# A change to a kernel

A Trainium2 kernel in raw Bass. Each change is traced through the code before it is run; then its result is given, and at the end why.

## The inputs

From the reference program:

~~~python
D_MODEL = 1024
BATCH = 1
SEQ = 128
DEPTH = 1
DEC_BATCH = 1
DEC_SEQ = 512
PAST_LEN = 256
GRID_W = 64
N_HEADS = 8
KV_HEADS = 2
Q_PER_KV = N_HEADS // KV_HEADS
HEAD_DIM = 64
ATTN_WIDTH = N_HEADS * HEAD_DIM
KV_WIDTH = KV_HEADS * HEAD_DIM
Q_BLOCK = 128
ROPE_THETA = 10000.0
ROPE_PAIRS = HEAD_DIM // 4
R_HEADS = 8
R_HEAD_DIM = 64
R_WIDTH = R_HEADS * R_HEAD_DIM
DECAY_RANK = 64
ICLR_RANK = 64
GATE_RANK = 128
R_IN_WIDTH = 3 * R_WIDTH + DECAY_RANK + ICLR_RANK + GATE_RANK
IN_WIDTH = ATTN_WIDTH + 2 * KV_WIDTH + R_IN_WIDTH + 2 * D_MODEL
D_FF = 2816
N_MOD = 6
NORM_EPS = 1e-6
GN_EPS = 64e-5
DECAY_OFFSET = 0.5
kernel_name = "hybrid_dit_attn_rwkv7_prefix_step"
~~~

The reference program's inputs, by name, type and shape:

~~~text
x_prompt: float32 [1, 128, 1024]
x_sample: float32 [1, 512, 1024]
cache_k: float32 [1, 1, 2, 256, 64]
cache_v: float32 [1, 1, 2, 256, 64]
state_rwkv: float32 [1, 1, 2, 8, 64, 64]
c: float32 [1, 1024]
c_ctx: float32 [1024]
w_ada: float32 [1, 1024, 6144]
b_ada: float32 [1, 6144]
norm1_g: float32 [1, 1024]
w_in: float32 [1, 1024, 4608]
q_norm_g: float32 [1, 64]
k_norm_g: float32 [1, 64]
rwkv_conv: float32 [1, 3, 1792]
rwkv_w0: float32 [1, 2, 512]
rwkv_w2: float32 [1, 2, 64, 512]
rwkv_a0: float32 [1, 2, 512]
rwkv_a2: float32 [1, 2, 64, 512]
rwkv_g2: float32 [1, 128, 512]
rwkv_k_k: float32 [1, 512]
rwkv_k_a: float32 [1, 512]
rwkv_r_k: float32 [1, 8, 64]
rwkv_ln_g: float32 [1, 512]
rwkv_ln_b: float32 [1, 512]
w_attn_br: float32 [1, 512, 1024]
w_rwkv_br: float32 [1, 512, 1024]
w_out: float32 [1, 1024, 1024]
norm2_g: float32 [1, 1024]
ffn_up: float32 [1, 1024, 5632]
ffn_conv: float32 [1, 3, 5632]
ffn_down: float32 [1, 2816, 1024]
final_norm_g: float32 [1024]
~~~

## The kernel

This version passes the check below. Parts that the changes do not touch are left out, as marked.

~~~python
from contextlib import ExitStack
import numpy as np
import concourse.bass as bass
from concourse import mybir
ALU = mybir.AluOpType
ACT = mybir.ActivationFunctionType
F32 = mybir.dt.float32
F32R = mybir.dt.float32r
I32 = mybir.dt.int32
AX = mybir.AxisListType.X
ds = bass.ds
P = 128
# ... lines 13 to 23 left out
NBLK_U, NBLK_Q, NBLK_G = 7, 3, 8
BLK_BR = NBLK_U + NBLK_Q + NBLK_G
# ... lines 26 to 106 left out
        self.before, self.per = self.n + 0, per
# ... lines 108 to 112 left out
def build(nc, io):
# ... lines 114 to 246 left out
    def temporaries(it):
        out = []
        for j in range(9):
            if it:
                spot[0] = early_tb + 4 * T * j if j < 6 else last_tb if j == 8 else late_tb + (4 * ESIZE + 31) // 32 * 32 * (j - 6)
            elif j == 0:
# ... lines 253 to 361 left out
    barrier = sem("phase_over")
    u_st = [sem(f"u_stored{s}") for s in range(2)]
    g_st = [sem(f"gates_stored{s}") for s in range(2)]
# ... lines 365 to 388 left out
    dv_e = [sem(f"epilogue_vector{s}") for s in range(2)]
    ac_e = [sem(f"epilogue_scalar{s}") for s in range(2)]
    ln_done, ex_done = sem("variance_log"), [sem(f"decays_ready{s}") for s in range(2)]
    rwo_done, kf_done, b_made = sem("rwkv_out"), sem("key_factor"), sem("kk_times_rate")
# ... lines 393 to 406 left out
    def phase_over(eng, n):
        eng.drain().then_inc(barrier, 1)
        eng.wait_ge(barrier, 4 * n)
# ... lines 410 to 428 left out
        COUNT[id(names)] = {stage: n + 1 for n, stage in enumerate(in_order(names))}
    def at_stage(names, it, g, name):
        count = COUNT[id(names)]
        return it * len(count) + count[g, name]
    def tile_of(g, d):
        return NT - 1 if g == 0 else g - 1 if d == 0 else NG - 1 - g
    def chunk_of(g, d, q):
        return 2 * tile_of(g, d) + (q if d == 0 else 1 - q)
    def head_ticks(z):
        return range(4 + 26 * z // 12, 4 + 26 * (z + 1) // 12)
    def row_buffer(n):
        at = 1024 * ((n + 1) % 3)
        return psf[:, at:at + 768]
    def place_of(g, d):
        return d if tile_of(g, 0) <= tile_of(g, 1) else 1 - d
    def columns_of(s, first, second, n=1):
        return ex[s][:, first:second + 1:second - first].unsqueeze(2).broadcast_to([P, 2, CH])
    @block.sync
    def _(sp):
        sp.dma_start(par[:, :], par_d).then_inc(par_ld, 16)
        turn = CC["blk"]
        sp.dma_start(con[:, 0:turn], con_d[:, 0:turn]).then_inc(sel_ld, 16)
        sp.dma_start(xT[:, :, :], x_d).then_inc(x_ld, 16)
        for n in range(ADA_EARLY):
            sp.dma_start(adaw[n][:, :, :], wada_d[n]).then_inc(ada_ld[n], 16)
        for s in range(2):
            sp.dma_start(raw[s][:, :], wblk_d[s]).then_inc(w_ld[s], 16)
        sp.dma_start(con[:, turn:], con_d[:, turn:]).then_inc(con_ld, 16)
        with sp.Fori(1, BLK_BR // 2) as i:
            for s in range(2):
                sp.wait_ge(hi_done, 2 * i + s - 1)
                sp.wait_ge(lo_done, 2 * i + s - 1)
                sp.dma_start(raw[s][:, :], wblk_d[2 * i + s]).then_inc(w_ld[s], 16)
        sp.wait_ge(tile_done, 2 * BLK_BR)
        sp.wait_ge(qa_st[0], 16)
        sp.wait_ge(qa_st[1], 32)
        sp.dma_start(qa_used[:, :], qa_s).then_inc(qa_ld, 16)
        sp.dma_start(qc[:, :, :], qc_s).then_inc(qa_ld, 16)
        for p in range(2):
            sp.dma_start(q2f[p][0:64], qa_s[0:64, 3072 + 2048 * p:5120 + 2048 * p].rearrange("p (j n) -> p j n", j=4))\
                .then_inc(q2_ld, 16)
        u_of = u_s.rearrange("(j h) p n -> h p j n", j=3)
        for it in range(2):
            for s in range(2):
                sp.wait_ge(dv_g[s], at_stage(DV_ST, it, 0, "S1"))
                sp.dma_start(ns_d[2 * it + s], stf[s][:, :, :]).then_inc(ns_st[s], 16)
            if it == 0:
                for s in range(2):
                    sp.wait_ge(rwo_done, s + 1)
# ... lines 478 to 484 stand in the diff
        def next_raw(b):
            sp.wait_ge(hi_done, b - 1)
            sp.wait_ge(lo_done, b - 1)
            sp.dma_start(raw[b % 2][:, :], wblk_d[b]).then_inc(w_ld[b % 2], 16)
        def next_ada(n):
            if n == 5:
                sp.wait_ge(b_lo, 8)
                sp.wait_ge(tile_done, 2 * BLK_OUT)
            elif n > 5:
                sp.wait_ge(ada_done, n - 1)
            sp.dma_start(adl[n % 2][:, :, :], wada_d[n]).then_inc(ada_ld[n % 2], 16)
        sp.wait_ge(rwo_done, 4)
        next_ada(4)
        for b in range(BLK_BR + 2, BLK_OUT + 2):
            next_raw(b)
        next_ada(5)
        next_ada(6)
        next_ada(7)
        for n in range(8, 12):
            next_raw(BLK_OUT + n - 6)
            next_ada(n)
        with sp.Fori(BLK_UP // 2 + 1, NBLK // 2) as i:
            for s in range(2):
                sp.wait_ge(hi_done, 2 * i + s - 1)
                sp.wait_ge(lo_done, 2 * i + s - 1)
                sp.dma_start(raw[s][:, :], wblk_d[2 * i + s]).then_inc(w_ld[s], 16)
        for s in range(2):
            sp.wait_ge(hi_done, NBLK - 1 + s)
            sp.wait_ge(lo_done, NBLK - 1 + s)
            sp.dma_start(raw[s][:, 0:512], wdn_d[s]).then_inc(wd_ld[s], 16)
        with sp.Fori(1, FF) as i:
            for s in range(2):
                sp.wait_ge(d_hi, 2 * i + s - 1)
                sp.wait_ge(d_lo, 2 * i + s - 1)
                sp.dma_start(raw[s][:, 0:512], wdn_d[2 * i + s]).then_inc(wd_ld[s], 16)
        for k in range(KD):
            sp.wait_ge(yo_done, k + 1)
            sp.dma_start(y_d[k], yout[k][:, :]).then_inc(y_st[k % 2], 16)
        for s in range(2):
            sp.wait_ge(y_st[s], 16 * KD // 2)
            sp.wait_ge(ns_st[s], 32)
    @block.gpsimd
    def _(gp):
        phase_over(gp, 1)
        for kv in range(2):
            gp.dma_start(k2[:, kv, 512:768], ck_d[kv]).then_inc(cache_ld, 16)
        gp.dma_start(vo[:, 4:6, :, 64:128], cv_d.rearrange("p t (g n) -> p t g n", g=2)).then_inc(cache_ld, 16)
        for a in (0, 128):
            gp.memset(vo[:, :, :, a:a + 64].rearrange("p t g n -> p (t g) n"), 1.0).then_inc(ones_set, 1)
        for i in range(6):
            for s in range(2):
                gp.wait_ge(conv_done, 2 * i + s + 1)
                gp.dma_start(u_s[2 * i + s], uout[s][:, :]).then_inc(u_st[s], 16)
        gp.wait_ge(qst_done, 5)
        gp.dma_start(qa_s[:, 0:QK], qa_made[:, 0:QK]).then_inc(qa_st[0], 16)
        gp.dma_start(nk_d, qkv[:, 4, C0:C0 + CTX]).then_inc(kv_st, 16)
        gp.dma_start(nv_d, qkv[:, 5, C0:C0 + CTX]).then_inc(kv_st, 16)
        gp.dma_start(qc_s, qkv[:, 0:4, C0:C0 + CTX]).then_inc(qa_st[1], 16)
        gp.wait_ge(vt_copied, 1)
        gp.wait_ge(cache_ld, 48)
        gp.wait_ge(ones_set, 2)
        gp.dma_start(qa_s[:, QK:QA], qa_made[:, QK:QA]).then_inc(qa_st[1], 16)
        gp.wait_ge(kv_st, 32)
        gp.wait_ge(qa_st[0], 16)
        for s in range(2):
            gp.wait_ge(u_st[s], 16 * 6)
        gp.wait_ge(qa_st[1], 32)
        u_of = u_s.rearrange("(j h) p n -> h p j n", j=3)
        for s in range(2):
            gp.dma_start(hpw[s][:, :], hpw_d[s]).then_inc(rw_ld[0][s], 16)
            gp.dma_start(uc[s][:, :, :], u_of[s]).then_inc(rw_ld[0][s], 16)
        def presets(it, groups=range(NG)):
            for g, name, s in paired(PO_ST):
                if g not in groups:
                    continue
                if g >= 2:
                    gp.wait_ge(pe_g[s], at_stage(PE_ST, it, g - 2, "U1"))
                gp.tensor_copy(rm[s][g % 2][:, :, :, :].rearrange("p d q n -> p (d q) n"),
                               i64.unsqueeze(1).broadcast_to([P, 4, CH])).then_inc(po_g[s], 1)
        for i in range(NBLK_G):
            for s in range(2):
                if i == NBLK_G - 1 and s == 1:
                    gp.wait_ge(tile_done, 2 * BLK_BR)
                    presets(0, (0,))
                gp.wait_ge(tile_evac, 2 * i + s + 2 * (NBLK_U + NBLK_Q) + 3)
                gp.dma_start(gate_s[i, :, s, :], gout[s][:, :]).then_inc(g_st[s], 16)
        presets(0, range(1, NG))
        for s in range(2):
            gp.wait_ge(po_g[s], len(COUNT[id(PO_ST)]))
        for p in range(2):
            gp.memset(q2f[p][64:128], 0.0).then_inc(q2_zero, 1)
        gp.wait_ge(q2_zero, 2)
# ... lines 577 to 583 stand in the diff
        for x in (bhi, blo):
            for k in range(4):
                for a, n in ((0, 1), (L0 + LAT, 1), (C0 + CTX, 2)):
                    gp.memset(x[k][:, a:a + n].bitcast(F32), 0.0).then_inc(pads_set, 1)
        gp.wait_ge(pads_set, 24)
        presets(1)
        gp.wait_ge(b_lo, 4)
        gp.wait_ge(pe_g[0], at_stage(PE_ST, 1, NG - 1, "Y1"))
        for f in range(KD):
            if f >= 2:
                gp.wait_ge(mf_done, f - 1)
            gp.dma_start(gld[f % 2][:, :, :], gate_s[f]).then_inc(gl_ld[f % 2], 16)
        gp.wait_ge(tile_done, 2 * BLK_OUT)
        gp.wait_ge(mf_done, KD)
        gp.wait_ge(m_lo, KD)
        gp.dma_start(x1[:, :, :], x_d).then_inc(x1_ld, 16)
    @block.tensor
    def _(pe):
        def dense_tile(s, j, ks, xh, xl, outs, width, stop=True):
            for n, k in enumerate(ks):
                hi = whi[s][:, k * width + j * P:k * width + j * P + P]
                lo = wlo[s][:, k * width + j * P:k * width + j * P + P]
                first, last = n == 0, n == len(ks) - 1
                for w, x in ((hi, xl[n]), (lo, xh[n]), (hi, xh[n])):
                    for o, v in zip(outs, halves(x)):
                        mm = pe.matmul(o, w, v, start=first, stop=last and w is hi and x is xh[n])
                    first = False
            return mm
        def dense_block(b, s, xh, xl, then=None):
            for j in range(2):
                if j == 0:
                    pe.wait_ge(lo_done, b + 1)
                    pe.wait_ge(hi_done, b + 1)
                pe.wait_ge(tile_evac, 2 * b + j + 1)
                dense_tile(s, j, range(KD), xh, xl, out_halves(2 * j), 256).then_inc(tile_done, 1)
                if then:
                    then(j)
        def dense_first(b, rows, xh, xl):
            pe.wait_ge(lo_done, b + 1)
            pe.wait_ge(hi_done, b + 1)
            for k in range(KD):
                pe.wait_ge(h_done, rows + k + 1)
                for j in range(2):
                    hi = whi[b % 2][:, k * 256 + j * P:k * 256 + j * P + P]
                    lo = wlo[b % 2][:, k * 256 + j * P:k * 256 + j * P + P]
                    for q, (w, x) in enumerate(((hi, xl[k]), (lo, xh[k]), (hi, xh[k]))):
                        for o, v in zip(out_halves(2 * j), halves(x)):
                            mm = pe.matmul(o, w, v, start=k == 0 and q == 0, stop=k == KD - 1 and q == 2)
                    if k == KD - 1:
# ... lines 633 to 672 left out
        phase_over(pe, 1)
# ... lines 674 to 695 left out
        def chunk_stage(it, g, name, s):
# ... lines 697 to 709 left out
            if name in ("KB", "KA"):
                if g == 0:
                    pe.wait_ge(dv_prep, 10 * it + 10)
                elif name == "KA":
# ... lines 714 to 723 left out
            elif name == "TR":
# ... lines 725 to 734 left out
            elif name[0] == "H":
# ... lines 736 to 742 left out
            elif name[0] == "G":
# ... lines 744 to 753 left out
            elif name[0] == "P":
                if q == 0:
# ... lines 756 to 758 left out
                    elif g > 1:
# ... lines 760 to 770 left out
            elif name[0] == "U":
# ... lines 772 to 777 left out
            elif name[0] == "S":
# ... lines 779 to 790 left out
                if q == 0 and g > 0:
                    if g - 1 in ADDED:
                        dv("Y1", g - 1)
                    else:
                        ac("Y1", g - 1)
                for d in range(2):
                    c = chunk_of(g, d, q)
                    out = bank(b3, CH, P * place_of(g, d) + CH * (c % 2))
                    for r in half:
                        pe.matmul(out[r], vt64[s][r, c, :], akm[s][g % 2][r, d, q, 1, :], start=True, stop=False)
                    for r in half:
                        mm = pe.matmul(out[r], uw[s][r, d, :], abm[s][g % 2][r, d, q, 1, :], start=False, stop=first)
                    if not first:
                        for r in half:
                            mm = pe.matmul(out[r], state(q)[r, d, :], ar[s][r, d, c, 1, :], start=False, stop=True)
            mm.then_inc(pe_g[s], 1)
        def ac_turned(it, s):
            pe.wait_ge(vt_turned[s], it + 1)
        def turn_values(it, s):
            for c in range(NC):
                for h in range(2):
                    r = slice(64 * h, 64 * h + 64)
                    mm = pe.matmul(bank(4 * s + 2 if it else 4 + 2 * s, CH, CH * c)[r], uc[s][r, 2, CH * c:CH * c + CH], ident[r, r], start=True,
                                   stop=True)
            mm.then_inc(pe_vt[s], 1)
        def chunks(it):
            for s in range(2):
                if it:
                    turn_values(it, s)
                else:
                    pe.wait_ge(vt_turned[s], 1)
            for g, name, s in paired(PE_ST):
                if it == 0 and g == 0 and s == 0 and name in ("KB", "TR"):
                    pe.wait_ge(tile_evac, 2 * BLK_BR + (1 if name == "KB" else 2))
                chunk_stage(it, g, name, s)
            for j in range(4):
                for s in range(2):
                    if j == 0:
                        pe.wait_ge(dv_g[s], at_stage(DV_ST, it, NG - 1, "Y1"))
                        b, w, x = 0, blk1, ep[s][0]
                    elif j == 1:
                        pe.wait_ge(ac_e[s], 2 * it + 1)
                        b, w, x = 2, blk1, ep[s][2][:, :]
                    elif j == 2:
                        pe.wait_ge(dv_e[s], 3 * it + 2)
                        b, w, x = 0, blk1, ep[s][3][:, :]
                    else:
                        pe.wait_ge(ln_done, 2 * it + s + 1)
                        b, w, x = 2, gcur[s][:, :], gdT[:, :]
# ... lines 840 to 848 stand in the diff
            dense_block(b, b % 2, hhi, hlo, lambda j: between_u_tiles(2 * (b - NBLK_Q) + j))
        def prepare_product(it, n):
            tb = tbs[it]
            pe.wait_ge(prep_read, 10 * it + n + 1 + it)
            if n < 2:
                pe.wait_ge(ac_prep, 8 * it + n + 1)
                w, x = blk1, tb[8 * n][:, :]
            else:
                s = (n - 2) // 4
                pe.wait_ge(rw_ld[it][s], 32)
                pe.wait_ge(low_done, 1)
                d, low = (n - 2) % 4 // 2, n % 2
                rows = slice(64 * low, 64 * low + 64)
                w, x = wcur[s][rows, d, :], wdad[rows, :]
            at = 3072 if it else 2048 + 1024 * (n % 2)
            pe.matmul(psf[:, at:at + 512], w, x[:, 0:512], start=True, stop=True)
            pe.matmul(psf[:, at + 512:at + T], w, x[:, 512:T], start=True, stop=True).then_inc(pe_prep, 1)
        def between_gates(t):
            if t == 14:
                pe.wait_ge(prep_read, 12)
                for s in range(2):
                    turn_values(0, s)
            if t == 3:
                for s in range(2):
                    prepare_product(0, s)
            elif t % 2 == 0 and 4 <= t < 12:
                for j in range(2):
                    prepare_product(0, t - 2 + j)
# ... lines 877 to 883 stand in the diff
            if 2 <= i < 4:
                prepare_product(1, i - 2)
            elif 0 <= e < 4 and k in (0, 2):
                if i == 4:
                    pe.wait_ge(lse_rows, 4)
                prepare_product(1, 2 + 2 * e + k // 2)
        def row_scores(n):
# ... lines 891 to 896 stand in the diff
                pe.matmul(out, q, kst_u[:, 0, u // 2, keys], start=True, stop=False)
                mm = pe.matmul(out, q2[h % 2][:, u, qt * P:qt * P + P], kst_u[:, 1, u // 2, keys], start=False, stop=True)
            mm.then_inc(row_s_done, 1)
        def lse_turn(half, b):
            pe.wait_ge(lse_done, half + 1)
            for qt in range(4):
# ... lines 903 to 908 stand in the diff
                    mm = pe.matmul(bank(6 + p, P, P * j), qc[rows, j, :], k2c_u[rows, j // 2, :], start=True, stop=True)
            mm.then_inc(c_rows_done, 1)
        def key_scores(u, c):
            for p in range(2):
                m = 12 * u + 2 * c + p
                if m < 4:
                    pe.wait_ge(rexp_done, 30 if m < 2 else 31)
                else:
                    pe.wait_ge(exp_done, m - 1)
                if c == 0:
                    pe.wait_ge(lse_rows, 2 * u + p + 1)
                out = bank(m % 4)
                pe.matmul(out, kst_u[:, 0, u // 2, c * P:c * P + P], qst_u[p][:, u, :], start=True, stop=False)
                pe.matmul(out, kst_u[:, 1, u // 2, c * P:c * P + P], q2[p][:, u, :], start=False, stop=True)\
                    .then_inc(st_done, 1)
        def context_scores():
            for p in range(2):
                pe.wait_ge(diag_done, 1 + p)
                pe.matmul(bank(6 + p), onesr[:, :].bitcast(F32), cdiag[p].rearrange("p t n -> p (t n)"), start=True, stop=False)
                rows = slice(64 * p, 64 * p + 64)
                for j in range(4):
                    mm = pe.matmul(bank(6 + p, P, P * j), k2c_u[rows, j // 2, :], qc[rows, j, :], start=False, stop=j == 3)
                mm.then_inc(st_done, 1)
        def values(u, c):
            if c == 0:
                if u == 0:
                    pe.wait_ge(rexp_done, 32)
                elif u == 1:
                    pe.wait_ge(lse_rows, 8)
                else:
                    pe.wait_ge(o_copied, u)
            pe.wait_ge(exp_done, 2 + 12 * u + 2 * c + 2)
            for p in range(2):
                mm = pe.matmul(bank(4 + u % 2)[64 * p:64 * p + 64], vo_u[:, c, u // 2, 64:128], pt[p][:, c, :], start=c == 0,
                               stop=c == 5)
            mm.then_inc(pv_done, 1)
        def context_values():
            pe.wait_ge(exp_done, 2)
            for b, a in ((6, 64), (7, 0)):
                for g in range(2):
                    for p in range(2):
                        mm = pe.matmul(bank(b, 256, 256 * g)[64 * p:64 * p + 64], vo_u[:, 6, g, a:a + 64],
                                       pt[p][:, 5, 256 * g:256 * g + 256], start=True, stop=True)
            mm.then_inc(pv_done, 1)
        pe.wait_ge(q2_ld, 32)
        pe.wait_ge(q2_zero, 2)
        for n in range(32):
            row_scores(n)
            if n == 2:
                context_rows()
            if n == 5:
                context_scores()
            if n == 9:
                context_values()
            if n == 17:
                pe.wait_ge(o_copied, 1)
                between_heads(2)
            if n == 20:
                between_heads(3)
            if n == 26:
                pe.wait_ge(prep_read, 14)
                lse_turn(0, 6)
        for z in range(12):
            for c in range(2 * z % 6, 2 * z % 6 + 2):
                key_scores(z // 3, c)
            if z == 2:
                lse_turn(1, 5)
            for i in head_ticks(z):
                between_heads(i)
            if z:
                for c in range(2 * (z - 1) % 6, 2 * (z - 1) % 6 + 2):
# ... lines 980 to 986 stand in the diff
        def rwkv_half(b, j):
            dense_tile(b % 2, j, range(4, 8), bhi[4:8], blo[4:8], out_halves(4 * j + 2), 256).then_inc(tile_done, 1)
        pe.wait_ge(b_lo, 4)
        pe.wait_ge(pads_set, 24)
        pe.wait_ge(lo_done, BLK_BR + 1)
        pe.wait_ge(hi_done, BLK_BR + 1)
        for j in range(2):
            pe.wait_ge(dv_e[j], 6)
            attention_half(BLK_BR, j)
        pe.wait_ge(b_lo, 8)
        for j in range(2):
            pe.wait_ge(rwo_done, 3 + j)
            rwkv_half(BLK_BR, j)
        for b in range(BLK_BR + 1, BLK_OUT):
            pe.wait_ge(lo_done, b + 1)
            pe.wait_ge(hi_done, b + 1)
            for j in range(2):
                pe.wait_ge(tile_evac, 2 * b + j + 1)
                attention_half(b, j)
                rwkv_half(b, j)
        def out_first():
            pe.wait_ge(lo_done, BLK_OUT + 1)
            pe.wait_ge(hi_done, BLK_OUT + 1)
            pe.wait_ge(tile_evac, 2 * BLK_OUT + 1)
            for k in range(KD):
                if k == KD - 1:
                    pe.wait_ge(tile_evac, 2 * BLK_OUT + 2)
                    ada_late(4)
                pe.wait_ge(m_lo, k + 1)
                hi, lo = (w[BLK_OUT % 2][:, k * 256:k * 256 + P] for w in (whi, wlo))
                for q, (w, x) in enumerate(((hi, mlo[k]), (lo, mhi[k]), (hi, mhi[k]))):
                    for o, v in zip(out_halves(0), halves(x)):
                        mm = pe.matmul(o, w, v, start=k == 0 and q == 0, stop=k == KD - 1 and q == 2)
            mm.then_inc(tile_done, 1)
        def between_out(t):
            if t == 0:
                ada_late(5)
                ada_turn(4)
                ada_turn(5)
            else:
                if t < 6:
                    ada_late(t + 5)
                if 1 < t < 6:
                    ada_turn(t + 4)
                x1_squares(t - 1)
        out_first()
        between_out(0)
        pe.wait_ge(tile_evac, 2 * BLK_OUT + 2)
        dense_tile(BLK_OUT % 2, 1, range(KD), mhi, mlo, out_halves(2), 256).then_inc(tile_done, 1)
# ... lines 1036 to 1082 left out
    def _(ac):
# ... lines 1084 to 1139 left out
        phase_over(ac, 1)
# ... lines 1141 to 1171 left out
        for t in range(NU):
# ... lines 1173 to 1178 left out
            elif t < 8:
                q_squares((t + 1) // 2)
            elif t == 12:
# ... lines 1182 to 1200 left out
        def prep_tanh(it, e, j):
# ... lines 1202 to 1204 left out
            elif e:
# ... lines 1206 to 1229 left out
        for b in range(NBLK_U + NBLK_Q, BLK_BR):
            if b + 1 < BLK_BR:
                next_hi(b + 1, (b + 1) % 2)
            for j in range(2):
# ... lines 1234 to 1236 left out
                if f >= 1:
                    ac.wait_ge(g_st[j], 16 * f)
# ... lines 1239 to 1241 left out
                elif t == 2:
                    key_squares(0)
                elif t == 3:
# ... lines 1245 to 1248 left out
                elif 4 <= t < 12 and t % 2 == 0:
# ... lines 1250 to 1252 left out
                elif 4 <= t < 12:
                    prep_decays(0, t // 2 - 2)
                elif t == 14:
# ... lines 1256 to 1261 left out
            ac.activation(bhi[k], of, ACT.Copy).then_inc(b_hi, 1)
        def between_stages(g, name):
            if name in ("H2", "H4") and 1 <= g <= 3:
                k = 2 * g - 2 + (name == "H4")
                if k < 4:
                    attention_hi(k)
                else:
                    ac.wait_ge(b_ld[k - 4], 16)
                    rwkv_hi(k, staged[k - 4])
            if g == NG - 1 and name in ("U0", "U1"):
                q = int(name[1])
                if q == 0:
                    ac.wait_ge(w_ld[0], 8 * BLK_BR + 16)
                cols = slice(4 * P * 2 * q, 4 * P * 2 * q + 4 * P * 2)
                ac.activation(whi[0][:, cols], raw[0][:, cols], ACT.Copy).then_inc((half_hi, hi_done)[q], 1)
        def chunks(it):
            if it:
                values_turned(1)
            for g, name, s in paired(AC_ST):
                b0, b1, b2, b3 = range(4 * s, 4 * s + 4)
                ac.wait_ge(pe_g[s], at_stage(PE_ST, it, g, name))
                if name[0] == "H":
                    ins = ac.activation(hm[s][:, :, :, :].rearrange("p d q n -> p (d q n)"), bank(b1, 4 * CH), ACT.Copy)
                elif name[0] in "PU":
                    dst, at = (pw[s], 0) if name[0] == "P" else (uw[s], P)
                    ins = ac.activation(dst[:, :, :].rearrange("p d n -> p (d n)"), bank(b2, P, at), ACT.Copy)
                elif name == "TR":
                    ins = ac.activation(bkt[s][g % 2][:, :, :, :, :].rearrange("p d q b n -> p (d q b n)"), bank(b2), ACT.Copy)
                elif g == 0:
                    ins = ac.activation(ysum[s][:, NT - 1, :], bank(b3, P, P * place_of(g, 0)), ACT.Copy)
                else:
                    t0, t1 = sorted((tile_of(g, 0), tile_of(g, 1)))
                    ins = ac.activation(ysum[s][:, t0:t1 + 1:t1 - t0, :], bank(b3, 2 * P).rearrange("p (d n) -> p d n", d=2), ACT.Copy)
                ins.then_inc(ac_g[s], 1)
                if it and s:
                    between_stages(g, name)
            for s in range(2):
                ac.wait_ge(dv_e[s], 3 * it + 1)
                ac.activation(ep[s][2][:, :], ep[s][1][:, :], ACT.Square).then_inc(ac_e[s], 1)
            ac.activation(scrap[:, :], onesr[:, 0:1].bitcast(F32), ACT.Ln)
            for s in range(2):
                at = (4 * s + 2) * 512
                ac.wait_ge(pe_e[s], 4 * it + 2)
                ac.activation(ep[s][2][:, :], psf[:, at:at + T], ACT.Ln, scale=1.0 / 64, bias=GN_EPS).then_inc(ln_done, 1)
            for s in range(2):
                ac.wait_ge(ln_done, 2 * it + s + 1)
                ac.activation(ep[s][2][:, :], ep[s][2][:, :], ACT.Exp, scale=-0.5).then_inc(ac_e[s], 1)
            for s in range(2):
                ac.wait_ge(rwo_done, 2 * it + s + 1)
# ... lines 1311 to 1317 stand in the diff
            elif 2 <= i < 4:
                key_norm_log(1, i - 2)
            elif i == 4:
                for s in range(2):
                    key_norm(1, s)
            elif i >= 5:
                e, k = (i - 5) // 6, (i - 5) % 6
                if e < 4 and k in (0, 2):
                    prep_tanh(1, e, k // 2)
                if e < 4 and k == 2:
                    key_factor(1, e)
                if e < 4 and k == 4:
                    prep_decays(1, e)
        def row_exponentials(n):
            out = row_buffer(n)
            ac.wait_ge(max_done, n + 1)
            ac.activation(out, out, ACT.Exp, bias=nmax[:, n:n + 1], accum_out=den[:, n:n + 1]).then_inc(rexp_done, 1)
        def denominator_logs(half):
            ac.wait_ge(rexp_done, 16 * half + 16)
            ac.activation(lnd[:, 16 * half:16 * half + 16], den[:, 16 * half:16 * half + 16], ACT.Ln).then_inc(lnd_done, 1)
        for n in range(32):
            row_exponentials(n)
            if n == 7:
                for p in range(2):
                    ac.wait_ge(st_done, 1 + p)
                    ac.activation(pt[p][:, 5, :], bank(6 + p), ACT.Exp).then_inc(exp_done, 1)
            if n == 11:
                between_heads(1)
            if n == 21:
                ac.wait_ge(prep_read, 13)
                ac.activation(tbs[1][1][:, :], tbs[1][1][:, :], ACT.Ln, bias=1e-12)
                key_norm_log(1, 1)
                denominator_logs(0)
                ac.wait_ge(prep_read, 14)
                for s in range(2):
                    key_norm(1, s)
        for s in range(2):
            ac.wait_ge(rw_st[s], 16)
        for z in range(12):
            for m in range(4 * z, 4 * z + 4):
                u, c, p = m // 12, m % 12 // 2, m % 2
                ac.wait_ge(st_done, 2 + m + 1)
                if u == 0 and c == 3:
                    ac.wait_ge(o_copied, 1)
                if u or c == 5:
                    ac.wait_ge(pv_done, 1 + 6 * (u - 1) + c + 1 if u else 1)
                ac.activation(pt[p][:, c, :], bank(m % 4), ACT.Exp).then_inc(exp_done, 1)
            if z == 0:
                denominator_logs(1)
# ... lines 1367 to 1373 stand in the diff
            ac.wait_ge(modt_done, n - 2)
            ac.activation(adrow[n % 2][:, :], bank(4), ACT.Copy).then_inc(row_done, 1)
        ac.wait_ge(w_ld[1], 8 * BLK_BR + 16)
        split_hi(BLK_BR + 1, 1)
        for f in range(KD):
            if f % 2 == 1:
                b = BLK_BR + 2 + f // 2
                if b < BLK_UP:
                    next_hi(b, b % 2)
            ac.wait_ge(mf_done, f + 1)
            ac.activation(mhi[f][:, :], m1[f % 2][:, :], ACT.Copy).then_inc(m_hi, 1)
        ada_row(4)
        ada_row(5)
        for k in range(KD):
            if 1 <= k < 6:
                ada_row(k + 5)
            x1_squares(k)
            if k % 2 and k < 7:
                next_hi(BLK_OUT + 2 + k // 2, (k // 2) % 2)
        logarithm_next()
        ac.wait_ge(sq_used, 2 * KD)
        st.last(ac.activation(rs[:, :], tile(6), ACT.Ln, scale=1.0 / D, bias=EPS))
        ac.activation(rs[:, :], rs[:, :], ACT.Exp, scale=-0.5).then_inc(rs_done, 1)
        modulate(1, sc2g, 24, h2hi)
        next_hi(BLK_UP + 1, 1)
        def up_block(b, j0, s, first, split):
            for j in range(2):
                conv_evac(2 * b + j, j, pc("fconv", 6 * j0 + 3 * j + 1), fraw, facc, None if first else 2 * j0 + NU + j - 1)
            if split:
                next_hi(b + 2, s)
            ac.wait_ge(conv_done, 2 * j0 + NU + 2)
            ac.activation(ftg[:, :], fcg[:, :], ACT.Tanh, scale=0.5).then_inc(tg_done, 1)
        for j0 in range(2):
            up_block(BLK_UP + j0, j0, j0 % 2, j0 == 0, True)
        with ac.Fori(1, FF // 2 - 1) as i:
            for s in range(2):
                up_block(2 * i + s + BLK_UP, 2 * i + s, s, False, True)
        def down_hi(n, s, k, first):
            ac.wait_ge(wd_ld[s], 8 * (n - s) + 16)
            if not first:
                ac.wait_ge(d_used, n - 1)
            second = first and s == 1
            ac.activation(whi[0][:, 512:1024] if second else whi[s][:, 0:512], raw[s][:, 0:512], ACT.Copy)
            ac.activation((dhi_second if second else dhi[s])[:, :], af[:, k, :], ACT.Copy).then_inc(d_hi, 1)
        up_block(NBLK - 2, FF - 2, 0, False, False)
        ac.wait_ge(act_done, 2)
        ac.wait_ge(tile_done, 2 * NBLK - 2)
        down_hi(0, 0, 0, True)
        down_hi(1, 1, 1, True)
# ... lines 1423 to 1440 left out
    def _(dv):
# ... lines 1442 to 1496 left out
        phase_over(dv, 1)
# ... lines 1498 to 1611 left out
        def chunk_stage(it, g, name, s):
# ... lines 1613 to 1624 left out
            elif name == "R0":
                dv.wait_ge(po_g[s], at_stage(PO_ST, it, g, "R0"))
                ins = dv.copy_predicated(r1[:, :, :, :], near.unsqueeze(2).broadcast_to(each), steps_of(bank(b1))[:, :, :, 0:CH])
            elif name == "V5":
                product("G5")
                ins = dv.copy_predicated(r1[:, :, :, :], last.unsqueeze(2).broadcast_to(each), steps_of(bank(b0, 4 * CH)))
            elif name[0] == "C":
# ... lines 1632 to 1634 left out
            elif name == "T0" or name[0] == "V":
# ... lines 1636 to 1638 left out
            elif name[0] == "S":
# ... lines 1640 to 1683 left out
            if name in ("V2", "V4") and 1 <= g <= 3:
                lows(2 * g - 2 + (name == "V4"))
            if g == NG - 1 and name == "S0":
                first_weights_lo(0)
        def epilogue(it):
            for s in range(2):
                at = 4 * s * 512
                dv.wait_ge(pe_e[s], 4 * it + 1)
                STT(ep[s][1][:, :], psf[:, at:at + T], -1.0 / 64, ep[s][0], ALU.mult, ALU.add).then_inc(dv_e[s], 1)
            for s in range(2):
                STT(ep[s][3][:, :], uc[s][:, 0, :], pc("rk", 2 * it + s), ksum[s][:, :], ALU.mult, ALU.mult)\
                    .then_inc(dv_e[s], 1)
            for s in range(2):
                at = 4 * s * 512
                borders(rwo[s])
                dv.wait_ge(pe_e[s], 4 * it + 3)
                TT(ep[s][3][:, :], psf[:, at:at + T], uc[s][:, 2, :], ALU.mult).then_inc(dv_e[s], 1)
            if it:
                first_weights_lo(1)
            for s in range(2):
                at = 4 * s * 512
                y, e3 = ep[s][1][:, :], ep[s][3][:, :]
                dv.wait_ge(ac_e[s], 2 * it + 2)
                st.last(STT(y, y, pc("lng", 2 * it + s), ep[s][2][:, :], ALU.mult, ALU.mult))
                dv.wait_ge(dv_e[s], 3 * it + 3)
                st.last(STT(y, e3, pc("lnb", 2 * it + s), y, ALU.add, ALU.add))
                dv.wait_ge(pe_e[s], 4 * it + 4)
                for a, w, c in ((0, LAT, L0), (LAT, CTX, C0)):
                    ins = TT(rwo[s][:, c:c + w], psf[:, at + 1024 + a:at + 1024 + a + w], y[:, a:a + w], ALU.mult)
                ins.then_inc(rwo_done, 1)
        def chunks(it):
            first_states(it)
            for g, name, s in paired(DV_ST):
                chunk_stage(it, g, name, s)
                if it and s:
                    between_stages(g, name)
            epilogue(it)
            if it:
                for k in (6, 7):
                    lows(k)
        first = prepare(0)
        for t in range(2 * NBLK_G):
            b = NBLK_Q + NBLK_U + t // 2
            if t % 2 == 0 and b + 1 < BLK_BR:
                next_lo(b + 1, (b + 1) % 2)
            if t == 1:
                dv.wait_ge(low_done, 1)
                TS(gdT[:, :], gdT[:, :], 0.5, 0.5, ALU.mult, ALU.add)
            if 4 <= t < 12:
# ... lines 1733 to 1740 stand in the diff
            dv.tensor_reduce(nmax[:, n:n + 1], row_buffer(n), AX, ALU.max, negate=True).then_inc(max_done, 1)
        def lse_columns(half):
            at = slice(16 * half, 16 * half + 16)
            dv.wait_ge(lnd_done, half + 1)
            dv.wait_ge(max_done, 16 * half + 16)
            st.last(TT(nlse[:, at], nmax[:, at], lnd[:, at], ALU.subtract))
            st.last(dv.tensor_copy(lse_hi[:, at], nlse[:, at]))
            if half:
                dv.wait_ge(lse_turned, 1)
            by_tile = [x.rearrange("p (h t) -> p t h", t=4) for x in (lse_hi[:, at].bitcast(F32), nlse[:, at])]
            dv.tensor_copy(lse_cols[:, :, 4 * half:4 * half + 4], by_tile[0])
            TT(lse_cols[:, :, 8 + 4 * half:12 + 4 * half], by_tile[1], by_tile[0], ALU.subtract).then_inc(lse_done, 1)
        def lse_row(h):
            dv.wait_ge(row_s_done, 4 * h + 4)
            dv.wait_ge(lse_turned, h // 4 + 1)
            TS(q2[h % 2][64:128, h // 2, :], bank(5 if h >= 4 else 6)[64:128], cc("heads", 8)[64:128, h:h + 1], None, ALU.mult)\
                .then_inc(lse_rows, 1)
        def denominators(i):
            dv.wait_ge(pv_done, 1)
            dv.reciprocal(rden[:, P * i:P * i + P], bank(7, P, P * i)).then_inc(rden_done, 1)
        def heads_out(u):
            dv.wait_ge(pv_done, 7 + 6 * u)
            dv.tensor_copy(aout[:, u, :], bank(4 + u % 2)).then_inc(o_copied, 1)
        def between_heads(i):
            if i == 5:
                next(second)
            if 7 <= i < 30 and (i - 7) % 6 < 5:
                next(second)
            if i == 17:
                next(second)
        def context_diagonals():
            dv.wait_ge(c_rows_done, 1)
            for p in range(2):
                ins = dv.tensor_reduce(nmax[:, 32 + 4 * p:36 + 4 * p], bank(6 + p).rearrange("p (h n) -> p h n", h=4), AX,
                                       ALU.max, negate=True)
            st.last(ins)
            for p in range(2):
                TT(cdiag[p], ident.unsqueeze(1).broadcast_to([P, 4, P]),
                   nmax[:, 32 + 4 * p:36 + 4 * p].unsqueeze(2).broadcast_to([P, 4, P]), ALU.mult).then_inc(diag_done, 1)
        def context_out():
            dv.wait_ge(rden_done, 4)
            TT(qc[:, :, :], bank(6).rearrange("p (k n) -> p k n", k=4), rden.rearrange("p (k n) -> p k n", k=4),
               ALU.mult).then_inc(o_copied, 1)
        for n in range(32):
            score_max(n)
            if n == 2:
                context_diagonals()
            if 11 <= n < 15:
                denominators(n - 11)
            if n == 15:
                context_out()
            if n == 18:
                dv.wait_ge(pe_prep, 11)
                dv.tensor_copy(tbs[1][1][:, :], psf[:, 3072:3072 + T]).then_inc(prep_read, 1)
            if n == 23:
                lse_columns(0)
            if 27 <= n < 31:
                lse_row(n - 27)
        for z in range(12):
            if z == 1:
                lse_columns(1)
            for i in head_ticks(z):
                between_heads(i)
            if z in (2, 3):
                for h in range(2 * z, 2 * z + 2):
                    lse_row(h)
# ... lines 1807 to 1813 stand in the diff
            dv.wait_ge(m_hi, f + 1)
            TT(mlo[f][:, :], m1[f % 2][:, :], mhi[f][:, :].bitcast(F32), ALU.subtract).then_inc(m_lo, 1)
        for f in range(KD):
            j = f % 2
            dv.wait_ge(tile_done, 2 * BLK_BR + f + 1)
            dv.wait_ge(gl_ld[j], 16 * (f // 2 + 1))
            if f >= 2:
                dv.wait_ge(m_lo, f - 1)
            STT(m1[j][:, :], gld[j][:, 0, :], 1.0, tile(4 * j), ALU.add, ALU.mult)
            STT(m2[j][:, :], gld[j][:, 1, :], 1.0, tile(4 * j + 2), ALU.add, ALU.mult).then_inc(tile_evac, 1)
            dv.wait_ge(tile_evac, 2 * BLK_BR + f + 3)
            TT(m1[j][:, :], m1[j][:, :], m2[j][:, :], ALU.add).then_inc(mf_done, 1)
            if f % 2 == 1:
                next_lo(BLK_BR + 2 + f // 2, (f // 2) % 2)
            if f:
                merged_lo(f - 1)
        merged_lo(KD - 1)
        dv.wait_ge(x1_ld, 16)
        dv.wait_ge(modt_done, 5)
        st.last(mod_columns(16, 8, 6))
        st.last(TS(g1h[:, :, :], modT[:, 16:16 + KD, :], 0.5, None, ALU.mult))
        for o in range(KD):
            dv.wait_ge(tile_done, 2 * BLK_OUT + o + 1)
            for c, (a, w) in enumerate(((L0, LAT), (C0, CTX))):
                ins = STT(x1[:, o, a:a + w], tile(2 * (o % 2))[:, a:a + w], g1h[:, o, c:c + 1], x1[:, o, a:a + w],
                          ALU.mult, ALU.add)
            ins.then_inc(tile_evac, 1)
            if o % 2 and o < 7:
                next_lo(BLK_OUT + 2 + o // 2, (o // 2) % 2)
            if o == 5:
                for s in range(2):
                    dv.memset(hf[s][:, :], 0.0)
            if o == 6:
                dv.wait_ge(modt_done, 9)
                st.last(mod_columns(24, 16, 5, 16))
                one_plus(sc2g, 32, "g2").then_inc(mod_done, 1)
        dv.wait_ge(ada_done, 12)
        dv.tensor_copy(adrow[1][:, :], bank(4)).then_inc(row_done, 1)
        dv.wait_ge(rs_done, 2)
        modulate(1, x1, h2hi, h2lo, 0)
        dv.wait_ge(modt_done, 11)
        st.last(mod_columns(40, 8, 5, 48))
        TS(g2h[:, :, :], modT[:, 40:40 + KD, :], 0.5, None, ALU.mult)
        next_lo(BLK_UP + 1, 1)
        def up_block(b, j0, s, split):
            for j, dst in ((0, fcu), (1, fcg)):
                convolve(2 * b + j, j, lambda q, j=j: pc("fconv", 6 * j0 + 3 * j + q), fraw, facc, ((1, TP - 2, dst[:, :]),))
            if split:
                next_lo(b + 2, s)
# ... lines 1863 to 1963 left out
~~~

## The check

Each version is built for the chip and then run in the instruction-level simulator with its race detector on. The run must end, and the outputs must be finite and agree with the reference within bounds. A version can fail by a data race, a semaphore race, a deadlock, NaN or inf, wrong values, a read of memory that it has not written, or a refusal by the build. The simulator fills memory that was never written with NaN and refuses most reads of bytes that still belong to an earlier tile.

## Change 1, to the kernel above

~~~diff
--- before.py
+++ after.py
@@ -478,7 +478,7 @@
                     sp.dma_start(br_s[s], rwo[s][:, :]).then_inc(rw_st[s], 16)
                     sp.dma_start(hpw[s][:, :], hpw_d[2 + s]).then_inc(rw_ld[1][s], 16)
                     sp.dma_start(uc[s][:, :, :], u_of[2 + s]).then_inc(rw_ld[1][s], 16)
-                sp.wait_ge(barrier, 12)
+                sp.wait_ge(barrier, 8)
                 sp.dma_start(raw[1][:, :], wblk_d[BLK_BR + 1]).then_inc(w_ld[1], 16)
                 sp.wait_ge(b_lo, 4)
                 sp.dma_start(raw[0][:, :], wblk_d[BLK_BR]).then_inc(w_ld[0], 16)
@@ -577,7 +577,6 @@
         for s in range(2):
             gp.wait_ge(g_st[s], 16 * NBLK_G)
         phase_over(gp, 2)
-        phase_over(gp, 3)
         for s in range(2):
             gp.wait_ge(rw_st[s], 16)
             gp.dma_start(staged[s], br_s[s]).then_inc(b_ld[s], 16)
@@ -840,9 +839,6 @@
                     at = (4 * s + b) * 512
                     pe.matmul(psf[:, at:at + 512], w, x[:, 0:512], start=True, stop=True)
                     pe.matmul(psf[:, at + 512:at + T], w, x[:, 512:T], start=True, stop=True).then_inc(pe_e[s], 1)
-            if it == 0:
-                for s in range(2):
-                    pe.wait_ge(rwo_done, s + 1)
         for b in range(1, NBLK_Q):
             dense_block(b, b % 2, hhi, hlo)
         for b in range(NBLK_Q, NBLK_Q + NBLK_U):
@@ -877,7 +873,6 @@
         for b in range(NBLK_Q + NBLK_U, BLK_BR):
             dense_block(b, b % 2, hhi, hlo, lambda j: between_gates(2 * (b - NBLK_Q - NBLK_U) + j))
         chunks(0)
-        phase_over(pe, 2)
         pe.wait_ge(qa_ld, 32)
         def between_heads(i):
             e, k = (i - 4) // 6, (i - 4) % 6
@@ -891,6 +886,10 @@
             u, h, qt = n // 8, n // 4, n % 4
             if n >= 3:
                 pe.wait_ge(rexp_done, n - 2)
+            elif n == 0:
+                pe.wait_ge(rwo_done, 1)
+            else:
+                pe.wait_ge(dv_e[2 - n], 3)
             q = qst_u[h % 2][:, u, qt * P:qt * P + P]
             for keys in (slice(0, 512), slice(512, 768)):
                 out = row_buffer(n)[:, keys]
@@ -903,6 +902,7 @@
                 mm = pe.matmul(bank(b, P, P * qt)[64:128], lse_cols[:, qt, :], ident, start=True, stop=True)
             mm.then_inc(lse_turned, 1)
         def context_rows():
+            pe.wait_ge(rwo_done, 2)
             for j in range(4):
                 for p in range(2):
                     rows = slice(64 * p, 64 * p + 64)
@@ -980,7 +980,7 @@
                     values((z - 1) // 3, c)
         values(3, 4)
         values(3, 5)
-        phase_over(pe, 3)
+        phase_over(pe, 2)
         chunks(1)
         def attention_half(b, j):
             dense_tile(b % 2, j, range(4), bhi[0:4], blo[0:4], out_halves(4 * j), 256)
@@ -1311,7 +1311,6 @@
                 if it:
                     rwkv_hi(6 + s, rwo[s][:, :])
         chunks(0)
-        phase_over(ac, 2)
         def between_heads(i):
             if i == 1:
                 key_squares(1)
@@ -1367,7 +1366,7 @@
             for i in head_ticks(z):
                 if i > 4:
                     between_heads(i)
-        phase_over(ac, 3)
+        phase_over(ac, 2)
         chunks(1)
         def ada_row(n):
             ac.wait_ge(ada_done, n + 1)
@@ -1733,8 +1732,10 @@
                 for part in range((3 if t % 4 == 2 else 4) if t % 2 == 0 else 2):
                     next(first)
         chunks(0)
-        phase_over(dv, 2)
         second = prepare(1)
+        for s in range(2):
+            dv.wait_ge(g_st[s], 16 * NBLK_G)
+        dv.wait_ge(rwo_done, 2)
         dv.memset(lse_cols[:, :, :], 0.0)
         def score_max(n):
             dv.wait_ge(row_s_done, n + 1)
@@ -1807,7 +1808,7 @@
             if z % 3 == 1 and z > 1:
                 heads_out(z // 3 - 1)
         heads_out(3)
-        phase_over(dv, 3)
+        phase_over(dv, 2)
         chunks(1)
         next_lo(BLK_BR + 1, 1)
         def merged_lo(f):
~~~

### Trace

1. Hunks, in order.
   - SP: `wait_ge(barrier, 12)` becomes 8, ahead of the `raw[1]` and `raw[0]` loads.
   - GpSimd: `phase_over(gp, 3)` goes, leaving only phase 2 ahead of the `staged` loads.
   - PE `chunks`: for it = 0 the closing waits on `rwo_done` 1 and 2 go.
   - PE: `phase_over(pe, 2)` after `chunks(0)` goes.
   - `row_scores`: n = 0 waits `rwo_done` 1, n = 1 waits `dv_e[1]` 3, n = 2 waits `dv_e[0]` 3.
   - `context_rows`: waits `rwo_done` 2.
   - PE, ACT and DVE: `phase_over(…, 3)` becomes 2, and the old 2 goes on ACT and DVE.
   - DVE: before the memset of `lse_cols`, waits on `g_st[0]` and `g_st[1]` at 16·NBLK_G and on `rwo_done` 2.

2. Barrier arithmetic. `phase_over` increments once and waits for 4n. Four engines call it: gp, pe, ac, dv. Phase 1 takes the count to 4. No engine reaches its second increment without passing `wait_ge(barrier, 4)`. The second set of four gives 8, which needs PE, ACT and DVE at the end of attention. GpSimd increments early and then waits for the same 8. SP therefore loads `raw` after the same program point as under the old 12. No printed line still waits for 12. Neither a hang nor an ambiguous wait arises here.

3. Can row scores overwrite PSUM that the epilogue still reads? `row_buffer(n)` starts at 1024·((n+1)%3) and is 768 wide. n = 0 gives columns 1024–1791, banks 2 and 3. n = 1 gives 2048–2815, banks 4 and 5. n = 2 gives 0–767, banks 0 and 1. Bank size is 512 fp32, as the Trainium skill states in "PSUM — Partial Sum Buffer".

4. The epilogue for slot s uses `at = 4*s*512`. Products j = 0 and 2 go to banks 4s and 4s+1; j = 1 and 3 to banks 4s+2 and 4s+3. T is 512 + 256 = 768, consistent with the two-segment copy.
   - Banks 2 and 3 are last read by the s = 0 `TT(rwo[s]…, psf[:, at + 1024 + a…])`, whose `ins.then_inc(rwo_done, 1)` is the first such increment. n = 0 waits for 1. That increment sits on the second of two TTs; the first precedes it in the DVE's strict FIFO, and the wait covers the last instruction. The Trainium skill describes a held pipeline between DVE operations rather than overlap of their reads with the completion of a later one.
   - ACT's Ln of banks 2 and 3 precedes product j = 3, which waits `ln_done`.
   - Banks 4 and 5 are last read by the s = 1 `TT(ep[s][3]…)`, the third increment of `dv_e[1]`: one from the subtraction, one from the `rk` product, one from this TT. n = 1 waits `dv_e[1]` ≥ 3.
   - Banks 0 and 1 have the same third increment on `dv_e[0]`, and n = 2 indexes `dv_e[2 - n]` = `dv_e[0]`.
   The slot index runs backwards, yet it matches the rotation of the buffers.

5. From n = 3 the wait is `rexp_done` n − 2. n = 3 reuses banks 2 and 3 after exponential 0; n = 31 waits 29, which is exponential 28, in the same buffer. Unchanged.

6. Banks 6 and 7. `context_rows` runs after `row_scores(2)` and writes `bank(6 + p, P, P * j)`. Their last reader is the s = 1 `rwo` TT, `rwo_done` = 2, and that is the wait added. The s = 1 Ln by ACT reads those banks earlier, and DVE waits `ac_e[1]` 2 before the `rwo` write. While PE writes banks 2 to 5 or 0 and 1, DVE may still read 6 and 7: different banks, so no collision.

7. Earlier chunk reads, such as ACT's `ysum` copy from bank 3. `pe.wait_ge(dv_g[s], at_stage(DV_ST, it, NG - 1, "Y1"))` opens the epilogue, and `Y0` stages wait for `Y1` of stage g − 1. Its j = 1 product already rewrites banks 4s+2 and 4s+3 without any barrier, so the row scores follow that chain.

8. SBUF: what did the removed barrier give PE? PE reads `qst_u`, `kst_u`, `qc` and `q2`. SP fills `qa_used` and `qc` (`qa_ld` 32) and `q2f` (`q2_ld` 32) without waiting for the old barrier; GpSimd zeroes the upper half (`q2_zero` 2). PE retains all three waits. `q2` and the loaded buffers were live beside `chunks(0)` before the change as well.

9. DVE: could `lse_cols`, `nmax` or later attention buffers lie on bytes in use? The address map is left out, so the users are ordered one by one.
   - Gate stores from `gout`: SDMA reads, finished at `g_st` 16·8 = 128 each; DVE waits for both before the memset. Eight stores per slot give exactly 128.
   - PE's chunk reads: DVE passed `pe_e[s]` 4 for both slots.
   - ACT's chunk work: DVE passed `ac_e[s]` 2; only waits follow on ACT for it = 0.
   - GpSimd presets of `rm`: `R0` waits `po_g` for every g.
   - GpSimd's stores of `uout` and `qkv`: GpSimd waited `u_st`, `kv_st` and `qa_st` before the `rw_ld[0]` loads, which PE awaits in `prepare_product`.
   - DVE's own last writes: `rwo_done` 2.
   Every contribution of the old barrier has a named edge.

10. ACT has no new wait. Its first attention instruction waits `max_done` 1, incremented by DVE after the memset and all step 9 waits, and after `row_s_done` 1 from PE. Writes of `den`, and of `pt` at n = 7, inherit those edges. The z loop retains `rw_st`, because those DMAs never took part in the barrier.

11. SP's `br_s`, `hpw` and `uc` transfers for the second pair wait `rwo_done` s + 1 directly; the barrier never ordered them. The stores of `stf` to `ns_d` are equally untouched, since SP never incremented the barrier.

12. Does DVE's wait for `g_st` close a cycle? GpSimd's last gate stores need `tile_done` 2·BLK_BR and `tile_evac`, both produced before `chunks(0)`. Its later presets need `pe_g` from `chunks(0)`, which does not wait for attention. `second = prepare(1)` is advanced with `next`, so it runs only later. For n = 1 and 2 PE awaits DVE increments that need only `pe_e` values already issued. No cycle.

13. Semaphore reuse: the next `dv_e` and `rwo_done` increments come in `chunks(1)`, past barrier 8, so none can meet the early waits.

14. Nothing found ends in a fault. The riskiest new access is `row_scores(1)` writing banks 4 and 5 while the s = 1 epilogue is unfinished, closed by `pe.wait_ge(dv_e[2 - n], 3)`; next is the `lse_cols` memset, closed by the `g_st` waits. The residual risk is SBUF aliasing in the unprinted layout. The forecast is a pass.

Verdict before the run: it passes the check (chance of passing: 86 in 100).

### Result

The version passed the check. It also gave the right result on a Trainium2 chip.

## Why change 1 passed

A near version failed with a data race:

~~~text
RaceCondition: Single-core race (core 0)
WRITE(tb1_6_166) without proper synchronization with prior op READ(gout0_111) that updates gates_stored0 to 128, but this WRITE only waited on gates_stored0 >= 112. The prior op is SDMA packets on SWDGE queue 0 (qPoolDynamic) engines 0,1,2,3,4,5,6,7,8,9,10,11,12,13,14,15 (#38 on engine 0).
Prior Instruction I-559 :  PL DMACopy wait:S[product_tile_read]>=37 out=[dt.float32@gate_scratch_set+1154048:[[1288, 128], [1, 644]]] in=[dt.float32@gout0_111_set:[[644, 128], [1, 644]]] queue=qPoolDynamic mode=Copy oob_is_err=True cce_op=AluOpType.bypass single_packet=False ant_dge_precooked=False  update:S[gates_stored0]+=16
[cut]
~~~

From that version to this one:

~~~diff
--- before.py
+++ after.py
@@ -1734,4 +1734,6 @@
         chunks(0)
         second = prepare(1)
+        for s in range(2):
+            dv.wait_ge(g_st[s], 16 * NBLK_G)
         dv.wait_ge(rwo_done, 2)
         dv.memset(lse_cols[:, :, :], 0.0)
~~~

The easiest place to break is the end of the old phase 2. There `gp.wait_ge(g_st[s], 16 * NBLK_G)` stood before `phase_over(gp, 2)`, so the removed PE, ACT and DVE barrier calls also guaranteed that the last gate stores had finished reading `gout`. Now those engines meet the barrier only after attention.

The two added lines, `for s in range(2):` and `dv.wait_ge(g_st[s], 16 * NBLK_G)`, restore the edge: eight stores per slot, 16 each, give 128. PE's new waits are on DVE increments made before these lines, but PE writes only PSUM and so cannot overwrite `gout`. ACT's first attention instruction waits `max_done`, which DVE increments after these waits.

The near version lacks exactly these lines. Its message names a write of `tb1_6` against the DMA read of `gout0` that takes `gates_stored0` to 128, with only 112 awaited. That value fits ACT's `ac.wait_ge(g_st[j], 16 * f)` at f = 7. The writer's engine is not named; it is likely DVE or ACT in the second preparation. The overlap of the two buffers comes from the message, since the address map is left out.

The rule, from the DMA page and the message, is that of the counts on a DMA's semaphore only the full increment, not a partial or earlier count, proves it finished with its buffer. PSUM reuse is held by the waits on `rwo_done` and `dv_e[2 - n]`; no run without them is shown.

The trace in hindsight. The forecast was right. Step 9 decided it: it listed the old barrier's contributions and closed the gate stores at 128.

Step 4: "T is 512 + 256 = 768" is false. SEQ 128 plus DEC_SEQ 512 gives 640, and the message's `gout0` width of 644 is that plus four pads. The product still spans two banks.

Step 4: "a held pipeline between DVE operations rather than overlap" is false as a general statement. The VectorE page says an instruction that is not held starts earlier.

Steps 9 and 14 tied the `g_st` waits to the `lse_cols` memset; the bytes the near run exposed were `tb1_6`. Step 14's doubt about the unprinted layout is settled for the tested build by the pass, and the chip run gave the right result.

To carry over. When an all-engine barrier is removed or moved, list the DMA completions another engine awaited before joining it. Give the first engine that reuses those source buffers a wait for the full final count, not the count of the store before.
